# A change to a kernel

A Trainium2 kernel in raw Bass. Each change is traced through the code before it is run; then its result is given, and at the end why.

## The inputs

From the reference program:

~~~python
D_MODEL = 1024
BATCH = 1
SEQ = 256
DEPTH = 2
GRID_W = 64
CTX_LEN = 256
D_FF = ((8 * D_MODEL // 3 + 255) // 256) * 256
HALF_STEP = 0.5
N_MOD = 9
RMS_EPS = 1e-6
NEG_INF = -1e30
CONV_CH = D_MODEL // 4
CONV_K = 3
POOL_CH = D_MODEL // 4
POOL_WINDOWS = (2, 4, 8, 16)
POOL_GROUP = POOL_CH // 4
NA_HEAD_DIM = 64
NA_CH = D_MODEL // 2
NA_HEADS = NA_CH // NA_HEAD_DIM
NA_KH_MAX = 8
NA_KW = 16
NA_QC = 16
NA_KB = NA_QC + NA_KW - 1
D_MIX = CONV_CH + POOL_CH + NA_CH
OFF_B = CONV_CH
OFF_C = 2 * CONV_CH
OFF_P = 3 * CONV_CH
OFF_Q = 3 * CONV_CH + POOL_CH
OFF_K = OFF_Q + NA_CH
OFF_V = OFF_K + NA_CH
D_IN = OFF_V + NA_CH
HEAD_DIM = 64
SWA_Q_HEADS = 8
SWA_KV_HEADS = 2
SWA_WINDOW = 128
SB_HEADS = 8
SB_Q_BLOCK = 128
MOBA_HEADS = 8
MOBA_BLOCK = 256
MOBA_TOPK = 3
MOBA_Q_CHUNK = 16
BRANCH_WIDTH = 512
N_BRANCHES = 3
D_FF_2 = 2816
CONV_WIDTH = 3
ROPE_THETA = 10000.0
D_IN_2 = sum(IN_SIZES)
_drawn_inputs = setup_inputs
def setup_inputs(seed=0):
    out = dict(first_inputs(seed))
    for name, value in second_inputs(seed + 1).items():
        if name != "x":
            out[name + "_2"] = value
    return out
def setup_inputs(seed=0):
    import zlib
    import numpy as np
    out = dict(_drawn_inputs(seed))
    spreads = {}
    factors = {'b_mod': 2.696,
     'norm_g': 3.592,
     'rpb': 8.0,
     'norm_mix_2': 3.762,
     'sinks_2': 7.261,
     'norm_ffn_2': 2.798,
     'conv_b_2': 5.707,
     'norm_final_2': 2.822}
    for name, (base, spread) in spreads.items():
        noise = np.random.default_rng([zlib.crc32(name.encode()), seed]).standard_normal(out[name].shape)
        drawn = base * np.exp(spread * noise) if base else spread * noise
        out[name] = __import__('jax').numpy.asarray(drawn.astype(out[name].dtype))
    for name, factor in factors.items():
        out[name] = (out[name] * factor).astype(out[name].dtype)
    return out
~~~

## The kernel

This version passes the check below. Parts that the changes do not touch are left out, as marked.

~~~python
import concourse.bass as bass
from concourse import mybir
from contextlib import ExitStack
import numpy as np
F32 = mybir.dt.float32
F32R = mybir.dt.float32r
ALU = mybir.AluOpType
ACT = mybir.ActivationFunctionType
AX = mybir.AxisListType
P = 128
D = 1024
KD = D // P
S = 256
DEPTH = 2
DFF = 2816
FT = DFF // P
THIRDS = (8, 8, 6)
EPS = 1e-6
# ... lines 19 to 22 left out
N_QKV = 30
N_GATE = 24
SWA_TILES = 6
Y_HI = (0, 1, 16, 17, 8, 9, 10, 11)
Y_LO = (2, 3, 18, 19, 12, 13, 14, 15)
Y_ORDER = (4, 5, 6, 0, 1, 2, 3, 7)
Y_JOINT = 3
JOINT = 3
SLOTS = 4
# ... lines 32 to 65 left out
        lo, hi = np.clip(t - w // 2, 0, S), np.clip(t + w - w // 2, 0, S)
# ... lines 67 to 77 left out
        self.kind, self.n, self.k, self.width, self.source, self.start = kind, n, k, width, source, start
        self.more = more
        self.quads = more.get("quads", False)
        self.stride = 4
def build_program(nc, x, c, ctx, c_ctx, w_mod, b_mod, norm_g, ffn_w_in, ffn_w_out, w_in, conv_w, pool_w,
                  pool_scale, rpb, w_out, final_g, norm_mix_2, w_in_2, b_gate_2, sinks_2, w_branch_2,
                  w_out_2, norm_ffn_2, w_up_2, conv_w_2, conv_b_2, w_down_2, norm_final_2, consts, out):
    K = 1024
    base = 17 * K
    region = {}
# ... lines 88 to 90 left out
        region[name] = at
        at += size
    top = [at]
    def fixed(name, shape, dt, offset):
        return nc.alloc_sbuf_tensor_at(name, shape, dt, offset=offset)
    def small(name, shape, dt=F32):
        t = fixed(name, shape, dt, top[0])
        top[0] += (int(np.prod(shape[1:])) * 4 + 31) // 32 * 32
        return t
    X = fixed("X", [P, KD, 512], F32, region["x"])
    H_hi = fixed("H_hi", [P, KD, 512], F32R, region["h"])
# ... lines 102 to 104 left out
    U = fixed("U", [P, N_IN, 512], F32, region["g"])
    U_r = fixed("U_r", [P, N_IN, 512], F32R, region["g"])
    T1 = fixed("T1", [P, KD, 512], F32, region["g"])
# ... lines 108 to 116 left out
    quad_first = [fixed("quad_first0", [P, KD, QUAD], F32, region["h"]), fixed("quad_first1", [P, KD, QUAD], F32, region["h"] + 16 * K),
                  fixed("quad_first2", [P, KD, QUAD], F32, region["g"] + 24 * K)]
    X2 = fixed("X2", [P, KD, S], F32, region["x"] + 24 * K)
    gates = fixed("gates", [P, N_GATE, S], F32, region["x"])
    H2_hi = fixed("H2_hi", [P, KD, S], F32R, region["x"] + 32 * K)
# ... lines 122 to 128 stand in the diff
    O_lo = fixed("O_lo", [P, 12, S], F32R, region["mod"] + 12 * K)
    tokens_out = fixed("tokens_out", [P, 2, D], F32, region["g"] + 16 * K)
    raw = fixed("raw", [P, SLOTS, 1024], F32, region["raw"])
    w_hi = fixed("w_hi", [P, SLOTS, 1024], F32R, region["hi"])
# ... lines 133 to 138 left out
    sq = fixed("sq", [P, 2, 512], F32, region["scr"] + 8 * K)
# ... lines 140 to 142 left out
    sb_e = [fixed(f"sb_e{j}", [P, 2, 384], F32, region["scr"] + 12 * K if j == 3 else region["g"] + (30 + 3 * j) * K)
            for j in range(4)]
    k_swap = fixed("k_swap", [P, S], F32, region["bias"] + 8 * K)
    rope_t = fixed("rope_t", [P, 2, S], F32, region["bias"] + 9 * K)
# ... lines 147 to 152 stand in the diff
    neg_max = small("neg_max", [P, 16])
    row_sum = small("row_sum", [P, 16])
    row_inv = small("row_inv", [P, 16])
    sink = small("sink", [P, DEPTH * 8])
# ... lines 157 to 176 left out
    n_row_tiles = (n_rows + P - 1) // P
# ... lines 178 to 190 left out
    def vec(name, index, n=1):
        i = vec_at[name] + index
        return vecs[:, bass.ds(i, n)] if not isinstance(i, int) else vecs[:, i:i + n]
# ... lines 194 to 197 left out
    psum = nc.alloc_psum_tensor("psum", [P, 8, 512], F32)
    bank = [psum[:, b, :] for b in range(8)]
    STAT = bank[4]
# ... lines 201 to 203 left out
    def sem(name):
        return nc.alloc_semaphore(name)
# ... lines 206 to 215 left out
    acc_done = sem("acc_done")
    acc_free = sem("acc_free")
# ... lines 218 to 223 left out
    mod_ready = sem("mod_ready")
# ... lines 225 to 231 left out
    sq_done = sem("sq_done")
    sq_added = sem("sq_added")
    stat_done = sem("stat_done")
    rms_done = sem("rms_done")
# ... lines 236 to 241 stand in the diff
    h_lo_done = sem("h_lo_done")
    memset_done = sem("memset_done")
    init_t = sem("init_t")
    init_copy = sem("init_copy")
# ... lines 246 to 282 left out
    final_mul = sem("final_mul")
# ... lines 284 to 286 left out
    plan = []
# ... lines 288 to 290 left out
    splits = [0]
    GLU_TILES = 2 * DEPTH * FT
    def gemm(kind, n, k, width, source, **more):
        ph = Phase(kind, n, k, width, source, units[0], **more)
        ph.g0 = hidden[0]
        ph.gm0 = hidden[0] - GLU_TILES
        ph.h0 = splits[0] - KD
        if kind == "branch":
            ph.merge0 = 8 * ph.more["layer"]
            ph.h0 = splits[0]
            splits[0] += KD
        if kind in ("glu", "conv_glu"):
            hidden[0] += n // 2
        if ph.quads:
# ... lines 305 to 319 stand in the diff
            plan.append(("mod_read", (0, "scale")))
        plan.append(("norm", nm))
        n_norm[0] += 1
# ... lines 323 to 340 left out
    def ffn(width, w1, w2, seg, stats, conv_layer=None, quads_at=(), then_read={}):
# ... lines 342 to 349 left out
    for layer in range(DEPTH):
# ... lines 351 to 369 left out
        width = S if last else 512
# ... lines 371 to 376 left out
        plan.append(("attend", attend))
        attend["after"] = gemm("residual", KD, KD, width, plain_source(w_out[layer]), seg=layer * 3 + 1, stats=True,
                               moving="y", norm_next=n_norm[0], attend=attend)
        norm("mod", width=width, seg=layer * 3 + 2)
# ... lines 381 to 389 stand in the diff
        plan.append(("attend", dict(block=2, layer=layer, streams=1, fill=fill)))
        br = w_branch_2[layer]
# ... lines 392 to 394 left out
        gemm("residual", KD, KD, S, plain_source(w_out_2[layer]), seg=None, stats=True, moving="merged",
             norm_next=n_norm[0])
        norm("plain", gain=("norm_ffn", layer * KD))
        ffn(S, w_up_2[layer], w_down_2[layer], None, True, conv_layer=layer)
# ... lines 399 to 416 left out
        return dict(n=n, what=what, pair=pair, qt=qt, layer=layer, c0=4 * (n % 4), masked=counts["masked"],
                    swa=counts["swa"], inv=counts["inv"], first=False)
# ... lines 419 to 430 left out
        two, layer = at_["streams"] == 2, at_["layer"]
# ... lines 432 to 470 left out
        layer = at_["layer"]
# ... lines 472 to 505 left out
    for kind, ph in plan:
# ... lines 507 to 517 left out
        for what, arg in ph["items"]:
# ... lines 519 to 557 left out
    for kind, ph in plan:
# ... lines 559 to 579 left out
        ph = at_["fill"]
# ... lines 581 to 585 left out
        what, hp = j["what"], j["pair"]
# ... lines 587 to 592 left out
    def quad_weights(q0, i, half):
        if isinstance(i, int):
            layer, col = (q0 + i) // LAYER_QUADS, (q0 + i) % LAYER_QUADS * QUAD
        else:
# ... lines 597 to 602 stand in the diff
            return None
        if m == "g":
            return g_lo_done, ph.more["hidden_end"] - ph.k + k + 1
        return h_lo_done, ph.h0 + k + 1
# ... lines 607 to 619 left out
    def moving_of(ph):
        m = ph.more.get("moving", "h")
        if ph.kind in ("glu",) or (m == "h" and ph.more.get("dst") == "U"):
            return H_hi, H_lo
        if m == "g":
            return (G_hi, G_lo) if ph.more["seg"] is not None else (G2_hi, G2_lo)
        return H2_hi, H2_lo
# ... lines 627 to 655 left out
        for kind, ph in plan:
# ... lines 657 to 682 left out
    def _(act):
        def split_ahead(ph, u, i):
            t = ph.start + u + AHEAD + ph.stride * i
            slot = (ph.start + u + AHEAD) % SLOTS
            if isinstance(t, int) and t >= total:
                return
            act.wait_ge(raw_in[slot], 16 * ((ph.start + u + AHEAD) // SLOTS + 1) + 16 // SLOTS * ph.stride * i)
            at_least(act, acc_done, t - 3)
            act.activation(w_hi[:, slot, :], raw[:, slot, :], ACT.Copy).then_inc(hi_done, 1)
        act.wait_ge(init_copy, 1)
        act.wait_ge(memset_done, 3)
        for s, name in enumerate(("c", "c_ctx")):
# ... lines 695 to 700 stand in the diff
        def act_quads():
# ... lines 702 to 726 stand in the diff
                    b = (ph.start + v) % 4
                    if k == "glu":
                        step_end = ph.start + ph.stride * (i + 1)
                        if v < 2:
                            act.wait_ge(acc_done, t + 1)
                            at_least(act, acc_free, step_end - ph.stride - 2 + 2 * v)
                            act.activation(sil[:, v, 0:width], bank[b][:, 0:width], ACT.Silu).then_inc(silu_done, 1)
                        else:
                            act.wait_ge(acc_free, step_end + 2 * (v - 3))
                            act.activation(G_hi[:, 2 * i + v - 2, 0:width], g32[:, v - 2, 0:width],
                                           ACT.Copy).then_inc(g_hi_done, 1)
                    elif k == "conv_glu":
                        layer, third = ph.more["layer"], ph.more["third"]
                        if u < 2 and not first:
                            hidden_hi(ph, i - 1, u)
                        f = (0 if u < 2 else FT) + third * 8 + 2 * i + u % 2
                        g = ph.g0 + 2 * i + u % 2
                        if u == 1:
# ... lines 745 to 751 stand in the diff
                        else:
                            at_least(act, g_lo_done, g - 1)
                            dst = g32
                        act.activation(dst[:, u % 2, 0:S], bank[b][:, 0:S], ACT.Identity,
                                       scale=vec("conv_w_2", (layer * 3 + 2) * 2 * FT + f),
                                       bias=vec("conv_b_2", layer * 2 * FT + f)).then_inc(conv0_done, 1)
                    elif k == "branch" and i == 2:
                        for e in range(2):
                            f = 2 * u + e
                            act.wait_ge(merge_step, ph.merge0 + 4 + u + 1)
                            ins = act.activation(H2_hi[:, f, :], merged[:, f, :], ACT.Copy)
                        ins.then_inc(h_hi_done, 2)
            n4, left = phase_steps(ph)
# ... lines 765 to 776 left out
        def hidden_hi(ph, i, e):
            act.wait_ge(g_mul_done, ph.gm0 + 2 * i + e + 1)
            act.activation(G2_hi[:, 2 * i + e, :], g32[:, e, 0:S], ACT.Copy).then_inc(g_hi_done, 1)
        def silu_conv(ph, i, e):
            act.wait_ge(acc_free, ph.start + 4 * i + e + 1)
# ... lines 782 to 791 stand in the diff
                seg = nm["seg"]
                for k in range(KD):
                    act.wait_ge(n_mul, nm["a0"] + k + 1)
                    for s in range(width // S):
# ... lines 796 to 810 stand in the diff
            for j in range(2):
                act.activation(U[:, 4 + j, 0:w], U[:, j, 0:w], ACT.Copy,
                               scale=vec("conv_w", (layer * 3 + 1) * 2 + j)).then_inc(mix_act, 1)
        def act_pooled(mx):
            layer = mx["layer"]
            for s in range(mx["streams"]):
                act.wait_ge(mix_pe, mx["pe0"] + 2 * s + 2)
                for j in range(2):
                    act.activation(U[:, 6 + j, s * S:s * S + S], bank[4 + s][:, j * S:j * S + S], ACT.Copy,
                                   scale=vec("pool_scale", layer * 2 + j)).then_inc(mix_act, 1)
        def act_unit(at_, q, part, parts):
# ... lines 822 to 824 left out
            if part == parts - 1:
                f = ph.more["tiles"][q]
                width = ph.more["widths"][q]
                src = bank[q % 2][:, 0:width]
# ... lines 829 to 833 left out
                else:
                    act.activation(gates[:, f - N_QKV, :], src, ACT.Identity,
                                   bias=vec("b_gate", at_["layer"] * N_GATE + f - N_QKV)).then_inc(acc_free, 1)
# ... lines 837 to 901 left out
        for kind, ph in plan:
# ... lines 903 to 915 left out
    def _(dve):
        def split_ahead(ph, u, i):
            t = ph.start + u + AHEAD + ph.stride * i
            slot = (ph.start + u + AHEAD) % SLOTS
            if isinstance(t, int) and t >= total:
                return
            dve.wait_ge(hi_done, t + 1)
            dve.tensor_tensor(w_lo[:, slot, :], raw[:, slot, :], w_hi[:, slot, :].bitcast(F32),
                              ALU.subtract).then_inc(lo_done, 1)
        def dve_vectors(tile):
            dve.wait_ge(init_t, tile + 1)
            used = min(P, n_rows - tile * P)
            dve.tensor_copy(vecs[:, tile * P:tile * P + used], bank[4 + tile % 2][:, 0:used]).then_inc(init_copy, 1)
        def dve_tokens():
            for tile in range(1, n_row_tiles):
                dve_vectors(tile)
            for f in range(KD):
# ... lines 933 to 938 stand in the diff
            dve.tensor_copy(mod_rows[:, :], bank[5][:, :]).then_inc(quad_rows, 1)
        def quad_sums(q):
            flat = modv[:, :, :, :, :].rearrange("p g a k s -> p (g a k s)")
            dst = flat[:, bass.ds(8 * q, 8)].rearrange("p (u s) -> p u s", s=2)
            src = bank[7][:, :].rearrange("p (u j r) -> p u r j", j=4, r=32)[:, :, 0:2, :]
            dve.wait_ge(quad_turned, q + 1)
            dve.tensor_reduce(dst, src, AX.X, ALU.add).then_inc(quad_summed, 1)
# ... lines 946 to 955 left out
        def dve_mod(seg, part):
            layer, i = seg // 3, seg % 3
            a0, a1 = (0, 2) if part == "scale" else (2, 3)
            n = (a1 - a0) * KD
            dst = modv[:, seg, a0:a1, :, :].rearrange("p a k s -> p (a k) s")
            dve.wait_ge(quad_summed, 6 * seg + 2 * a1)
            for s in range(2):
                ins = dve.tensor_tensor(dst[:, :, s], dst[:, :, s], vec("b_mod", layer * 72 + i * 24 + a0 * KD, n), ALU.add)
# ... lines 964 to 967 left out
            if part == "scale":
                for s in range(2):
                    ins = dve.scalar_tensor_tensor(modv[:, seg, 1, :, s], modv[:, seg, 1, :, s], 1.0,
                                                   vec("norm_g", layer * 24 + i * 8, KD), ALU.add, ALU.mult)
# ... lines 972 to 987 stand in the diff
                        if v >= 2:
                            g = ph.g0 + 2 * i + v - 2
                            dve.wait_ge(acc_done, t + 1)
                            dve.wait_ge(silu_done, g + 1)
                            at_least(dve, g_lo_done, g - 1)
                            dve.tensor_tensor(g32[:, v - 2, 0:width], bank[b][:, 0:width], sil[:, v - 2, 0:width],
                                              ALU.mult).then_inc(acc_free, 2)
                    elif k == "conv_glu":
                        layer, third = ph.more["layer"], ph.more["third"]
# ... lines 997 to 1002 stand in the diff
                                                 ALU.mult, ALU.add).then_inc(conv1_done, 1)
                        dve.wait_ge(conv1_done, m + 1)
                        dve.scalar_tensor_tensor(dst[:, 2:S], bank[b][:, 0:S - 2],
                                                 vec("conv_w_2", layer * 3 * 2 * FT + f), dst[:, 2:S],
                                                 ALU.mult, ALU.add).then_inc(acc_free, 1)
                        if u >= 2:
                            dve.wait_ge(acc_free, t + 1)
# ... lines 1010 to 1012 left out
                    elif k == "residual":
                        f = 4 * i + u
                        dve.wait_ge(acc_done, t + 1)
                        if ph.more["seg"] is None:
                            dve.tensor_tensor(X2[:, f, :], bank[b][:, 0:S], X2[:, f, :], ALU.add).then_inc(acc_free, 1)
                        else:
                            for s in range(width // S):
                                cols = slice(s * S, s * S + S)
                                ins = dve.scalar_tensor_tensor(X[:, f, cols], bank[b][:, cols],
# ... lines 1022 to 1032 stand in the diff
                    elif k == "branch":
                        g = gates[:, 8 * i + 2 * u:8 * i + 2 * u + 2, :].rearrange("p f t -> p (f t)")
                        m = merged[:, 2 * u:2 * u + 2, :].rearrange("p f t -> p (f t)")
                        tmp = sil[:, u % 2, :]
                        dve.wait_ge(gate_done, 3 * ph.more["layer"] + i + 1)
                        dve.wait_ge(acc_done, t + 1)
                        if i == 0:
                            dve.tensor_tensor(m, bank[b][:, :], g, ALU.mult).then_inc(acc_free, 1)
                        else:
                            dve.tensor_tensor(tmp, bank[b][:, :], g, ALU.mult).then_inc(acc_free, 1)
                            dve.wait_ge(acc_free, t + 1)
                            dve.tensor_tensor(m, m, tmp, ALU.add).then_inc(merge_step, 1)
# ... lines 1045 to 1049 left out
            n4, left = phase_steps(ph)
            if k == "branch":
                for i in range(n4):
                    step(i, i == 0, i == n4 - 1)
            else:
# ... lines 1055 to 1089 stand in the diff
            dve.wait_ge(acc_free, mx["unit_of"][5])
            dve.tensor_tensor(U[:, 0:2, 0:w], U[:, 4:6, 0:w], U[:, 0:2, 0:w], ALU.mult).then_inc(mix_dve, 1)
            for j in range(2):
# ... lines 1093 to 1095 left out
                dve.scalar_tensor_tensor(y[:, :, 1:S], z[:, :, 0:S - 1], vec("conv_w", layer * 6 + j), y[:, :, 1:S],
                                         ALU.mult, ALU.add).then_inc(mix_dve, 1)
                dve.wait_ge(mix_dve, d0 + 2 * j + 2)
                dve.scalar_tensor_tensor(y[:, :, 0:S - 1], z[:, :, 1:S], vec("conv_w", layer * 6 + 4 + j), y[:, :, 0:S - 1],
                                         ALU.mult, ALU.add).then_inc(mix_dve, 1)
# ... lines 1101 to 1110 left out
        def dve_pooled(mx):
            w = mx["streams"] * S
            dve.wait_ge(mix_act, mx["act0"] + 2 + 2 * mx["streams"])
            src = U[:, 6:8, 0:w]
# ... lines 1115 to 1263 left out
                    dve_conv_out(at_["mixed"])
                elif what == "pooled":
                    dve_pooled(at_["mixed"])
# ... lines 1267 to 1278 stand in the diff
                dve_norm(ph)
            elif kind == "attend":
                dve_attend(ph)
        for q in range(4):
            dve.wait_ge(final_t, q + 1)
            tb, fh = q // 2, q % 2
            dve.tensor_copy(tokens_out[:, tb, fh * 512:fh * 512 + 512], bank[q][:, :]).then_inc(final_copy, 1)
    @blk.gpsimd
# ... lines 1287 to 1292 stand in the diff
        def pool_w_load(layer):
            for g in range(4):
                lo = HD * (g % 2)
                pool.dma_start(pool_bd[lo:lo + HD, g // 2, lo:lo + HD], pool_w[layer, g]).then_inc(s_small, 16)
        def bias_load(layer):
            for b in range(2):
                for h in range(8):
                    src = bass.AP(tensor=rpb.tensor, offset=rpb[layer, h].offset + (5 - b) * 31 - 48,
                                  ap=[[1, 64], [31, 6], [1, 64]])
                    pool.dma_start(bias_t[64 * b:64 * b + 64, h, :, :], src).then_inc(s_bias, 16)
# ... lines 1303 to 1305 left out
        def square_sum(r, width):
            at_least(pool, stat_done, r)
            for k in range(1, KD - 1):
                pool.wait_ge(sq_done, KD * r + k + 1)
                if k > 1:
                    pool.wait_ge(sq_added, (KD - 2) * r + k - 1)
                pool.tensor_tensor(sq_sum[:, 0:width], sq[:, 0, 0:width] if k == 1 else sq_sum[:, 0:width],
                                   sq[:, k % 2, 0:width], ALU.add).then_inc(sq_added, 1)
        def pool_gemm(ph):
            k, width = ph.kind, ph.width
            if k in ("glu", "conv_glu"):
                hi, lo = (G_hi, G_lo) if k == "glu" else (G2_hi, G2_lo)
                def step(i, first, last):
                    for e in range(2):
                        g = ph.g0 + 2 * i + e
                        pool.wait_ge(g_hi_done, g + 1)
                        pool.tensor_tensor(lo[:, 2 * i + e, 0:width], g32[:, e, 0:width],
# ... lines 1323 to 1329 stand in the diff
                        f = 2 * u + e
                        pool.wait_ge(h_hi_done, ph.h0 + 2 * u + 2)
                        pool.tensor_tensor(H2_lo[:, f, :], merged[:, f, :], H2_hi[:, f, :].bitcast(F32),
                                           ALU.subtract).then_inc(h_lo_done, 1)
        def pool_mixers(mx):
            streams = mx["streams"]
            n = [mx["pool0"]]
            def step(ins):
                ins.then_inc(mix_pool, 1)
                n[0] += 1
                pool.wait_ge(mix_pool, n[0])
            pool.wait_ge(acc_free, mx["unit_of"][7])
            pool.wait_ge(s_tables, 16)
            for s in range(streams):
# ... lines 1344 to 1348 left out
                src, dst = pool_a, pool_b
                for g, (left, right, lo_, hi_) in enumerate(((1, 0, 1, 280), (1, 1, 2, 279), (2, 2, 4, 277), (4, 4, 8, 272))):
# ... lines 1351 to 1355 left out
                    src, dst = dst, src
                step(pool.tensor_tensor(pool_c[:, s, :, :], pool_c[:, s, :, :], U[:, 6:8, a:a + S], ALU.subtract))
                assert n[0] == mx["q_pool"][s]
        def pool_rope(r):
            w, t0 = len(r["tiles"]), r["tiles"][0]
            cos = table("cos").unsqueeze(1).to_broadcast([P, w, S])
            pool.wait_ge(rope_pe, r["r"] + 1)
# ... lines 1363 to 1376 stand in the diff
            elif kind == "gemm" and ph.kind != "fill":
                pool_gemm(ph)
            elif kind == "norm":
# ... lines 1380 to 1394 left out
    def _(pe):
# ... lines 1396 to 1443 left out
        def y_product(ph, o, slot, k, start, stop):
            wh, wl = (w[:, slot, k * P:k * P + P] for w in (w_hi, w_lo))
            xh, xl = U_r[:, Y_HI[k], 0:ph.width], U_r[:, Y_LO[k], 0:ph.width]
            pe.matmul(o[:, 0:ph.width], wh, xh, start=start, stop=False)
# ... lines 1448 to 1462 stand in the diff
                    v = u
                    b_w = b
# ... lines 1465 to 1468 left out
                    joint = first and ph.kind != "branch" and moving_wait(ph, 0) and m in ("h", "g", "merged")
                    if joint and u == 0:
                        pe.wait_ge(lo_done, t + JOINT)
                        if m == "g":
                            pe.wait_ge(acc_free, ph.start - (2 if ph.more["seg"] is not None else 1))
# ... lines 1474 to 1476 left out
                                    [(v, k) for k in range(kk - 2, kk) for v in range(JOINT)]
                        else:
# ... lines 1479 to 1485 stand in the diff
                            pe.matmul(o, wh, xh[:, k, 0:width], start=k == 0, stop=False)
                            pe.matmul(o, wl, xh[:, k, 0:width], start=False, stop=False)
                            ins = pe.matmul(o, wh, xl[:, k, 0:width], start=False, stop=k == kk - 1)
                            if k == kk - 1:
                                ins.then_inc(acc_done, 1)
# ... lines 1491 to 1501 left out
                    if ph.kind == "branch":
                        for half in range(2):
                            for k in range(kk):
# ... lines 1505 to 1509 left out
                                ins = pe.matmul(o, wh, xl[:, 4 * i + k, :], start=False, stop=k == kk - 1)
                    elif m == "y":
                        for k in range(kk):
# ... lines 1513 to 1519 stand in the diff
                            pe.matmul(o, wh, xh[:, k, 0:width], start=k == 0, stop=False)
                            pe.matmul(o, wl, xh[:, k, 0:width], start=False, stop=False)
                            ins = pe.matmul(o, wh, xl[:, k, 0:width], start=False, stop=k == kk - 1)
                    ins.then_inc(acc_done, 1)
            n4, left = phase_steps(ph)
# ... lines 1525 to 1537 stand in the diff
            for tb in range(width // P):
                pe.matmul(STAT[:, tb:tb + 1], sq_sum[:, tb * P:tb * P + P], ones[:, 0:1], start=tb == 0, stop=False)
            pe.wait_ge(sq_done, KD * (r + 1))
            for tb in range(width // P):
# ... lines 1542 to 1551 stand in the diff
                for q in range(4):
                    tb, fh = q // 2, q % 2
                    pe.wait_ge(final_mul, KD + KD)
# ... lines 1555 to 1566 left out
        def pe_mix_step(at_, k):
# ... lines 1568 to 1574 left out
            first, last = k == Y_ORDER[0], k == Y_ORDER[-1]
# ... lines 1576 to 1757 left out
        for kind, ph in plan:
# ... lines 1759 to 1789 left out
~~~

## The check

Each version is built for the chip and then run in the instruction-level simulator with its race detector on. The run must end, and the outputs must be finite and agree with the reference within bounds. A version can fail by a data race, a semaphore race, a deadlock, NaN or inf, wrong values, a read of memory that it has not written, or a refusal by the build. The simulator fills memory that was never written with NaN and refuses most reads of bytes that still belong to an earlier tile.

## Change 1, to the kernel above

~~~diff
--- before.py
+++ after.py
@@ -122,7 +122,10 @@
     H2_lo = fixed("H2_lo", [P, KD, S], F32R, region["x"] + 40 * K)
     U2 = fixed("U2", [P, N_QKV, S], F32, region["g"])
     merged = fixed("merged", [P, KD, S], F32, region["g"] + 30 * K)
-    T2 = fixed("T2", [P, KD, S], F32, region["g"])
+    T2 = fixed("T2", [P, KD, S], F32, region["g"] + 30 * K)
+    XG_hi = fixed("XG_hi", [P, KD, S], F32R, region["mod"])
+    XG_lo = fixed("XG_lo", [P, KD, S], F32R, region["mod"] + 8 * K)
+    spread_copy = fixed("spread_copy", [P, S], F32, region["bias"] + 10 * K)
     G2_hi = fixed("G2_hi", [P, 8, S], F32R, region["g"])
     G2_lo = fixed("G2_lo", [P, 8, S], F32R, region["g"] + 8 * K)
     O_hi = fixed("O_hi", [P, 12, S], F32R, region["mod"])
@@ -147,6 +150,8 @@
     const = small("const", [P, CONSTS.shape[1]])
     ones = small("ones", [P, P])
     eps = small("eps", [P, 1])
+    eps2 = small("eps2", [P, 1])
+    gain2 = small("gain2", [P, KD])
     rstd_tok = small("rstd_tok", [P, 4])
     warm = small("warm", [P, 5 + 8 * DEPTH])
     modv = small("modv", [P, 6, 3, KD, 2])
@@ -236,6 +241,12 @@
     rstd_done = sem("rstd_done")
     diag_done = sem("diag_done")
     rstd_spread = sem("rstd_spread")
+    xg_hi = sem("xg_hi")
+    xg_lo = sem("xg_lo")
+    gain_done = sem("gain_done")
+    stat_mixed = sem("stat_mixed")
+    rs_done = sem("rs_done")
+    rs_copied = sem("rs_copied")
     n_mul = sem("n_mul")
     n_aff = sem("n_aff")
     h_hi_done = sem("h_hi_done")
@@ -305,15 +316,28 @@
             ph.quad0 = quads[0]
             quads[0] += n // 4
         units[0] += n
+        if plan and plan[-1][0] == "norm" and plan[-1][1]["kind"] in ("plain", "double"):
+            ph.more["raw_first"] = nm = plan[-1][1]
+            nm["next"] = ph
         plan.append(("gemm", ph))
         return ph
     n_norm = [0]
     affines = [0]
+    shifts = [0]
+    raws = [0]
+    rs_count = [0]
     def norm(kind, **more):
-        nm = dict(kind=kind, r=n_norm[0], h0=splits[0], a0=affines[0], **more)
-        if kind in ("mod", "plain"):
+        nm = dict(kind=kind, r=n_norm[0], h0=splits[0], a0=affines[0], f0=shifts[0], x0=raws[0], rs0=rs_count[0], **more)
+        if kind != "final":
             splits[0] += KD
             affines[0] += KD
+            if kind == "mod":
+                shifts[0] += KD
+            else:
+                raws[0] += KD
+                rs_count[0] += 4 * (more["gain"][0] == "norm_ffn")
+                before = [ph for what, ph in plan if what == "gemm"][-1]
+                before.more["raw_split"] = nm
         plan.append(("norm_stats", nm))
         if more.get("ahead"):
             plan.append(("quads", None))
@@ -381,9 +405,8 @@
         ffn(width, ffn_w_in[layer, 1], ffn_w_out[layer, 1], layer * 3 + 2, True,
             quads_at=() if last else (("glu", 0), ("glu", 1), ("glu", 2)),
             then_read={} if last else {0: ((2, "gate"),), 2: ((3, "scale"), (3, "gate"))})
-    norm("renorm", gain=("final_g", 0))
     for layer in range(DEPTH):
-        norm("plain", gain=("norm_mix", layer * KD))
+        norm("double" if layer == 0 else "plain", gain=("norm_mix", layer * KD))
         gemm("store", SWA_TILES, KD, S, plain_source(w_in_2[layer]), moving="h", dst="U2", f0=0)
         fill = gemm("fill", N_QKV - SWA_TILES + N_GATE, KD, S, plain_source(w_in_2[layer], SWA_TILES * P), moving="h", dst="U2",
                     tiles=tuple(range(SWA_TILES, N_QKV + N_GATE)), widths=(S,) * (N_QKV - SWA_TILES + N_GATE), layer=layer)
@@ -597,6 +620,14 @@
             layer = (q0 + 1) // LAYER_QUADS
             col = (q0 - layer * LAYER_QUADS) * QUAD + i * QUAD
         return kpc(w_mod[layer])[:, 4 * half:4 * half + 4, bass.ds(col, QUAD)]
+    def gain_of(nm, k):
+        if nm["kind"] == "double":
+            return gain2[:, k:k + 1]
+        return vec(nm["gain"][0], nm["gain"][1] + k)
+    def spread_of(nm):
+        return STAT[:, S:2 * S] if nm["kind"] == "double" else STAT[:, 0:S]
+    def stat_width(nm):
+        return 512 if nm["kind"] == "double" else nm.get("width", S)
     def moving_wait(ph, k):
         m = ph.more.get("moving", "h")
         if ph.kind == "branch" or m == "y":
@@ -695,6 +726,7 @@
             ins = act.activation(c_pad[:, :, s], vec(name, 0, KD), ACT.Silu)
         ins.then_inc(c_ready, 1)
         def act_tokens():
+            act.activation(warm[:, 0:1], eps[:, 0:1], ACT.Sqrt)
             for f in range(KD):
                 act.wait_ge(init_copy, f + n_row_tiles + 1)
                 square(0, f, X[:, f, :])
@@ -702,25 +734,37 @@
             for t in range(AHEAD):
                 act.wait_ge(raw_in[t], 16)
                 act.activation(w_hi[:, t, :], raw[:, t, :], ACT.Copy).then_inc(hi_done, 1)
-        def square(r, k, src):
+        def square(r, k, src, gain=None):
             if isinstance(k, int):
                 at_least(act, sq_added, (KD - 2) * r + (k - 2 if k > 2 else k // 2))
                 if k == 1:
                     at_least(act, stat_done, r)
             else:
                 act.wait_ge(sq_added, k + (KD - 2) * r - 2)
-            act.activation(sq[:, k % 2, 0:src.shape[-1]], src, ACT.Square).then_inc(sq_done, 1)
+            ins = act.activation(sq[:, k % 2, 0:src.shape[-1]], src, ACT.Square)
+            if gain is not None:
+                ins = act.activation(sq[:, k % 2, S:2 * S], src, ACT.Square, scale=gain)
+            ins.then_inc(sq_done, 1)
         def act_gemm(ph):
             k = ph.kind
             squares = k == "residual" and ph.more["stats"]
             def square_after(f):
                 act.wait_ge(acc_free, ph.start + f + 1)
-                square(ph.more["norm_next"], f, X[:, f, 0:ph.width] if ph.more["seg"] is not None else X2[:, f, :])
+                src = X[:, f, 0:ph.width] if ph.more["seg"] is not None else X2[:, f, :]
+                nm = ph.more.get("raw_split")
+                square(ph.more["norm_next"], f, src, vec("final_g", f) if nm and nm["kind"] == "double" else None)
+                if nm:
+                    if nm["kind"] == "double":
+                        act.wait_ge(gain_done, 1)
+                    act.activation(XG_hi[:, f, :], src, ACT.Copy, scale=gain_of(nm, f)).then_inc(xg_hi, 1)
             width = ph.width
+            if squares:
+                act.activation(warm[:, ph.more["norm_next"]:ph.more["norm_next"] + 1], eps[:, 0:1], ACT.Sqrt)
             def step(i, first, last, n_units=ph.stride):
                 for u in range(n_units):
                     t = ph.start + u + ph.stride * i
-                    split_ahead(ph, u, i)
+                    if not (first and u == 0 and "raw_first" in ph.more):
+                        split_ahead(ph, u, i)
                     if squares and not (first and u == 0):
                         square_after(4 * i + u - 1)
                     v = u
@@ -745,7 +789,10 @@
                             silu_conv(ph, i, 0)
                         if u == 2:
                             silu_conv(ph, i, 1)
-                        act.wait_ge(acc_done, t + 1)
+                        if first and "raw_first" in ph.more:
+                            act.wait_ge(rs_done, ph.more["raw_first"]["rs0"] + u + 1)
+                        else:
+                            act.wait_ge(acc_done, t + 1)
                         if u < 2:
                             at_least(act, g_mul_done, g - GLU_TILES - 1)
                             dst = sil
@@ -782,10 +829,14 @@
             act.activation(sil[:, e, 0:S], sil[:, e, 0:S], ACT.Silu).then_inc(silu_done, 1)
         def act_norm_stats(nm):
             r, width = nm["r"], nm.get("width", S)
-            act.activation(warm[:, r:r + 1], eps[:, 0:1], ACT.Sqrt)
+            if "next" in nm:
+                split_ahead(nm["next"], 0, 0)
             act.wait_ge(stat_done, r + 1)
-            act.activation(rstd_tok[:, 0:width // P], STAT[:, 0:width // P], ACT.Sqrt, scale=1.0 / D, bias=eps[:, 0:1]) \
-               .then_inc(rms_done, 1)
+            ins = act.activation(rstd_tok[:, 0:width // P], STAT[:, 0:width // P], ACT.Sqrt, scale=1.0 / D, bias=eps[:, 0:1])
+            if nm["kind"] == "double":
+                act.wait_ge(stat_mixed, 1)
+                ins = act.activation(rstd_tok[:, 2:4], rstd_tok[:, 2:4], ACT.Sqrt, scale=1.0 / D, bias=eps2[:, 0:1])
+            ins.then_inc(rms_done, 1)
         def act_norm(nm):
             r, width = nm["r"], nm.get("width", S)
             if nm["kind"] == "mod":
@@ -796,15 +847,10 @@
                         ins = act.activation(T1[:, k, s * S:s * S + S], T1[:, k, s * S:s * S + S], ACT.Identity,
                                              scale=modv[:, seg, 1, k, s:s + 1], bias=modv[:, seg, 0, k, s:s + 1])
                     ins.then_inc(n_aff, 1)
-            elif nm["kind"] == "plain":
-                name, at0 = nm["gain"]
+            elif nm["kind"] in ("plain", "double"):
                 for k in range(KD):
                     act.wait_ge(n_mul, nm["a0"] + k + 1)
-                    act.activation(T2[:, k, :], T2[:, k, :], ACT.Copy, scale=vec(name, at0 + k)).then_inc(n_aff, 1)
-            elif nm["kind"] == "renorm":
-                for k in range(KD):
-                    act.wait_ge(final_mul, k + 1)
-                    square(r + 1, k, X2[:, k, :])
+                    act.activation(H2_hi[:, k, :], T2[:, k, :], ACT.Copy).then_inc(h_hi_done, 1)
         def act_conv(mx):
             layer, w = mx["layer"], mx["streams"] * S
             act.wait_ge(mix_dve, mx["dve0"] + 1)
@@ -933,6 +979,9 @@
                 dve.wait_ge(init_t, n_row_tiles + f + 1)
                 dve.tensor_copy(X[:, f, :], bank[f % 4][:, :]).then_inc(init_copy, 1)
         dve_vectors(0)
+        def dve_gains():
+            dve.wait_ge(init_copy, n_row_tiles)
+            dve.tensor_tensor(gain2[:, :], vec("final_g", 0, KD), vec("norm_mix", 0, KD), ALU.mult).then_inc(gain_done, 1)
         def quad_to_rows(q):
             dve.wait_ge(quad_pe, 2 * q + 2)
             at_least(dve, quad_turned, q)
@@ -972,16 +1021,41 @@
             elif i != 1:
                 ins = dve.tensor_scalar(modv[:, seg, 2, :, :], modv[:, seg, 2, :, :], 0.5, None, ALU.mult)
             ins.then_inc(mod_ready, 1)
+        def m_of(ph):
+            return ph.more.get("moving", "h")
+        def spread_raw(ph, u):
+            nm = ph.more["raw_first"]
+            o = bank[(ph.start + u) % 4][:, 0:S]
+            dve.wait_ge(acc_done, ph.start + u + 1)
+            dve.tensor_tensor(o, o, spread_copy[:, :], ALU.mult).then_inc(rs_done, 1)
+        def raw_low(ph, f):
+            nm = ph.more["raw_split"]
+            src = X[:, f, 0:S] if nm["kind"] == "double" else X2[:, f, :]
+            dve.wait_ge(xg_hi, nm["x0"] + f + 1)
+            if nm["kind"] == "double":
+                dve.wait_ge(gain_done, 1)
+            dve.scalar_tensor_tensor(XG_lo[:, f, :], src, gain_of(nm, f), XG_hi[:, f, :].bitcast(F32), ALU.mult, ALU.subtract) \
+               .then_inc(xg_lo, 1)
         def dve_gemm(ph):
             k, width = ph.kind, ph.width
+            nm_first = ph.more.get("raw_first")
+            if nm_first:
+                dve.wait_ge(rs_copied, nm_first["x0"] // KD + 1)
             if k == "residual":
                 dve.wait_ge(acc_free, ph.start)
+                if m_of(ph) == "merged":
+                    dve.wait_ge(final_mul, KD)
                 if ph.more["seg"] is not None:
                     dve.wait_ge(mod_ready, 2 * ph.more["seg"] + 2)
             def step(i, first, last, n_units=ph.stride):
+                raw = first and nm_first is not None
+                if raw and k == "conv_glu":
+                    for u in range(3):
+                        spread_raw(ph, u)
                 for u in range(n_units):
                     t = ph.start + u + ph.stride * i
-                    split_ahead(ph, u, i)
+                    if not (raw and u == 0):
+                        split_ahead(ph, u, i)
                     v = u
                     b = (ph.start + v) % 4
                     if k == "glu":
@@ -997,6 +1071,8 @@
                         f = (0 if u < 2 else FT) + third * 8 + 2 * i + u % 2
                         dst = (sil if u < 2 else g32)[:, u % 2, 0:S]
                         m = 2 * ph.gm0 + 4 * i + u
+                        if raw and u == 3:
+                            spread_raw(ph, u)
                         dve.wait_ge(conv0_done, m + 1)
                         dve.scalar_tensor_tensor(dst[:, 1:S], bank[b][:, 0:S - 1],
                                                  vec("conv_w_2", (layer * 3 + 1) * 2 * FT + f), dst[:, 1:S],
@@ -1022,11 +1098,15 @@
                                                                modv[:, ph.more["seg"], 2, f, s:s + 1], X[:, f, cols],
                                                                ALU.mult, ALU.add)
                             ins.then_inc(acc_free, 1)
+                        if "raw_split" in ph.more and not (first and u == 0):
+                            raw_low(ph, f - 1)
                     elif k == "store":
                         f = ph.more["f0"] + 4 * i + u
                         dst = U if ph.more["dst"] == "U" else U2
                         dve.wait_ge(acc_done, t + 1)
-                        if first and ph.more.get("scale_first"):
+                        if raw:
+                            dve.tensor_tensor(dst[:, f, 0:width], bank[b][:, 0:width], spread_copy[:, :], ALU.mult).then_inc(acc_free, 1)
+                        elif first and ph.more.get("scale_first"):
                             dve.tensor_scalar(dst[:, f, 0:width], bank[b][:, 0:width], SCALE, None, ALU.mult).then_inc(acc_free, 1)
                         else:
                             dve.tensor_copy(dst[:, f, 0:width], bank[b][:, 0:width]).then_inc(acc_free, 1)
@@ -1055,35 +1135,53 @@
                 repeat(dve, n4, step)
             if left:
                 step(n4, False, True, left)
+            if "raw_split" in ph.more:
+                raw_low(ph, KD - 1)
         def dve_norm_stats(nm):
-            r, width, kind = nm["r"], nm.get("width", S), nm["kind"]
+            r, width = nm["r"], stat_width(nm)
+            if "next" in nm:
+                split_ahead(nm["next"], 0, 0)
+            if nm["kind"] == "double":
+                dve.wait_ge(stat_done, r + 1)
+                dve.tensor_scalar(rstd_tok[:, 2:4], STAT[:, 0:2], EPS, None, ALU.mult).then_inc(rstd_done, 1)
+                dve.wait_ge(rstd_done, r + 1)
+                dve.tensor_tensor(rstd_tok[:, 2:4], rstd_tok[:, 2:4], STAT[:, 2:4], ALU.add).then_inc(stat_mixed, 1)
+            doubled = 1 if "double" in seen_kinds or nm["kind"] == "double" else 0
+            seen_kinds.append(nm["kind"])
             dve.wait_ge(rms_done, r + 1)
             dve.reciprocal(rstd_tok[:, 0:width // P], rstd_tok[:, 0:width // P]).then_inc(rstd_done, 1)
-            dve.wait_ge(rstd_done, r + 1)
+            dve.wait_ge(rstd_done, r + 1 + doubled)
             for tb in range(width // P):
                 ins = dve.tensor_scalar(rstd_diag[:, tb, :], ident, rstd_tok[:, tb:tb + 1], None, ALU.mult)
             ins.then_inc(diag_done, 1)
         def dve_norm(nm):
             r, width, kind = nm["r"], nm.get("width", S), nm["kind"]
             dve.wait_ge(rstd_spread, r + 1)
-            if kind in ("mod", "plain"):
-                src, dst, hi = (X, T1, H_hi) if kind == "mod" else (X2, T2, H2_hi)
-                if kind == "mod":
-                    dve.wait_ge(mod_ready, 2 * nm["seg"] + 1)
-                m0 = nm["a0"]
+            if kind == "mod":
+                dve.wait_ge(mod_ready, 2 * nm["seg"] + 1)
+                m0 = nm["f0"]
                 for k in range(KD + 2):
                     if k < KD:
-                        dve.tensor_tensor(dst[:, k, 0:width], src[:, k, 0:width], STAT[:, 0:width], ALU.mult) \
+                        dve.tensor_tensor(T1[:, k, 0:width], X[:, k, 0:width], STAT[:, 0:width], ALU.mult) \
                            .then_inc(n_mul, 1)
                     if k >= 2:
                         dve.wait_ge(n_aff, m0 + k - 1)
-                        dve.tensor_copy(hi[:, k - 2, 0:width], dst[:, k - 2, 0:width]).then_inc(h_hi_done, 1)
-            else:
+                        dve.tensor_copy(H_hi[:, k - 2, 0:width], T1[:, k - 2, 0:width]).then_inc(h_hi_done, 1)
+            elif kind == "final":
                 name, at0 = nm["gain"]
                 for k in range(KD):
-                    src, dst = (X, X2) if kind == "renorm" else (X2, T2)
-                    dve.scalar_tensor_tensor(dst[:, k, :], src[:, k, 0:S], vec(name, at0 + k), STAT[:, 0:S],
+                    dve.scalar_tensor_tensor(T2[:, k, :], X2[:, k, :], vec(name, at0 + k), STAT[:, 0:S],
                                              ALU.mult, ALU.mult).then_inc(final_mul, 1)
+            else:
+                dve.tensor_copy(spread_copy[:, :], spread_of(nm)).then_inc(rs_copied, 1)
+                for k in range(KD):
+                    src = X[:, k, 0:S] if kind == "double" else X2[:, k, :]
+                    dve.scalar_tensor_tensor(T2[:, k, :], src, gain_of(nm, k), spread_of(nm), ALU.mult, ALU.mult).then_inc(n_mul, 1)
+        def dve_renorm():
+            for k in range(KD):
+                dve.scalar_tensor_tensor(X2[:, k, :], X[:, k, 0:S], vec("final_g", k), STAT[:, 0:S],
+                                         ALU.mult, ALU.mult).then_inc(final_mul, 1)
+        seen_kinds = []
         def dve_conv_in(mx):
             layer, streams = mx["layer"], mx["streams"]
             w, d0 = streams * S, mx["dve0"]
@@ -1267,12 +1365,15 @@
         for kind, ph in plan:
             if kind == "tokens":
                 dve_tokens()
+                dve_gains()
             elif kind == "quads":
                 dve_quads()
             elif kind == "mod_read":
                 dve_mod(*ph)
             elif kind == "gemm" and ph.kind != "fill":
                 dve_gemm(ph)
+                if "raw_first" in ph.more and ph.more["raw_first"]["kind"] == "double":
+                    dve_renorm()
             elif kind == "norm_stats":
                 dve_norm_stats(ph)
             elif kind == "norm":
@@ -1287,6 +1388,7 @@
     def _(pool):
         pool.memset(ones[:, :], 1.0)
         pool.memset(eps[:, :], EPS)
+        pool.memset(eps2[:, :], EPS * EPS)
         pool.memset(c_pad[:, :, :], 0.0)
         pool.memset(pool_bd[:, :, :], 0.0).then_inc(memset_done, 3)
         pool.dma_start(sink[:, :], sinks_2.rearrange("l h -> (l h)").partition_broadcast(P)).then_inc(s_small, 16)
@@ -1323,7 +1425,8 @@
                                            hi[:, 2 * i + e, 0:width].bitcast(F32), ALU.subtract).then_inc(g_lo_done, 1)
                 repeat(pool, phase_steps(ph)[0], step)
             elif k == "residual" and ph.more["stats"]:
-                square_sum(ph.more["norm_next"], width)
+                nm = ph.more.get("raw_split")
+                square_sum(ph.more["norm_next"], stat_width(nm) if nm else width)
             elif k == "branch":
                 for u in range(4):
                     for e in range(2):
@@ -1363,14 +1466,12 @@
             pool.tensor_tensor(U2[:, t0:t0 + w, :], U2[:, t0:t0 + w, :], cos, ALU.mult).then_inc(rope_pool, 1)
         def pool_norm(nm):
             kind, width = nm["kind"], nm.get("width", S)
-            if kind in ("mod", "plain"):
+            if kind != "final":
                 src, hi, lo = (T1, H_hi, H_lo) if kind == "mod" else (T2, H2_hi, H2_lo)
                 for k in range(KD):
                     pool.wait_ge(h_hi_done, nm["h0"] + k + 1)
                     pool.tensor_tensor(lo[:, k, 0:width], src[:, k, 0:width], hi[:, k, 0:width].bitcast(F32),
                                        ALU.subtract).then_inc(h_lo_done, 1)
-            elif kind == "renorm":
-                square_sum(nm["r"] + 1, S)
         for kind, ph in plan:
             if kind == "tokens":
                 square_sum(0, 512)
@@ -1448,15 +1549,18 @@
             pe.matmul(o[:, 0:ph.width], wl, xh, start=False, stop=False)
             return pe.matmul(o[:, 0:ph.width], wh, xl, start=False, stop=stop)
         def pe_gemm(ph):
-            if ph.kind == "branch":
-                xh, xl = O_hi, O_lo
-            elif ph.more.get("moving") != "y":
-                xh, xl = moving_of(ph)
             width, kk = ph.width, ph.k
             m = ph.more.get("moving", "h")
             if ph.kind == "branch":
                 pe.wait_ge(o_done, ph.more["outs"])
             def step(i, first, last, n_units=ph.stride):
+                raw = ph.more.get("raw_first") if first else None
+                if ph.kind == "branch":
+                    xh, xl = O_hi, O_lo
+                elif raw:
+                    xh, xl = XG_hi, XG_lo
+                elif m != "y":
+                    xh, xl = moving_of(ph)
                 for u in range(n_units):
                     t = ph.start + u + ph.stride * i
                     b = (ph.start + u) % 4
@@ -1479,7 +1583,13 @@
                             at_least(pe, acc_free, ph.start - (1 if m == "merged" else 0))
                             order = [(v, k) for k in range(kk) for v in range(JOINT)]
                         for v, k in order:
-                            if v == 0:
+                            if raw and v == 0:
+                                if k == 2:
+                                    pe_stats(raw)
+                                if k == 5:
+                                    pe_spread(raw)
+                                pe.wait_ge(xg_lo, raw["x0"] + k + 1)
+                            elif v == 0:
                                 pe.wait_ge(*moving_wait(ph, k))
                             wh, wl = (w[:, (b + v) % 4, k * P:k * P + P] for w in (w_hi, w_lo))
                             o = bank[(b + v) % 4][:, 0:width]
@@ -1513,7 +1623,7 @@
                             ins = y_product(ph, bank[b], b_w, k, k == 0, k == kk - 1)
                     else:
                         for k in range(kk):
-                            if first and v == 0 and moving_wait(ph, k):
+                            if v == 0 and (first and moving_wait(ph, k) or after_raw(ph, i)):
                                 pe.wait_ge(*moving_wait(ph, k))
                             wh, wl = w_hi[:, b_w, k * P:k * P + P], w_lo[:, b_w, k * P:k * P + P]
                             o = bank[b][:, 0:width]
@@ -1525,13 +1635,20 @@
             if ph.kind == "branch":
                 for i in range(n4):
                     step(i, i == 0, i == n4 - 1)
+            elif "raw_first" in ph.more and n4 > 2:
+                step(0, True, False)
+                step(1, False, False)
+                with pe.Fori(2, n4) as i:
+                    step(i, False, False)
             else:
                 repeat(pe, n4, step)
             if left:
                 step(n4, False, True, left)
+        def after_raw(ph, i):
+            return "raw_first" in ph.more and isinstance(i, int) and i == 1
         spread_read = []
-        def pe_norm_stats(nm):
-            r, width = nm["r"], nm.get("width", S)
+        def pe_stats(nm):
+            r, width = nm["r"], stat_width(nm)
             if spread_read:
                 pe.wait_ge(*spread_read[-1])
             pe.wait_ge(sq_added, (KD - 2) * (r + 1))
@@ -1542,10 +1659,19 @@
                 ins = pe.matmul(STAT[:, tb:tb + 1], sq[:, 1, tb * P:tb * P + P], ones[:, 0:1], start=False,
                                 stop=tb == width // P - 1)
             ins.then_inc(stat_done, 1)
+        def pe_spread(nm):
+            r, width = nm["r"], stat_width(nm)
             pe.wait_ge(diag_done, r + 1)
             pe.matmul(STAT[:, 0:width], ones[:, :], rstd_diag[:, 0:width // P, :], start=True, stop=True) \
               .then_inc(rstd_spread, 1)
-            spread_read.append((n_mul, nm["a0"] + KD) if nm["kind"] in ("mod", "plain") else (final_mul, KD))
+            if nm["kind"] == "mod":
+                spread_read.append((n_mul, nm["a0"] + KD))
+            elif nm["kind"] != "final":
+                spread_read.append((acc_free, nm["next"].start + 4))
+        def pe_norm_stats(nm):
+            if "next" not in nm:
+                pe_stats(nm)
+                pe_spread(nm)
         def pe_norm(nm):
             if nm["kind"] == "final":
                 pe.wait_ge(acc_free, total)
~~~

### Trace

1. Hunks in order.
- `T2` moves to `g + 30K`; new `XG_hi`/`XG_lo` at `mod` and `mod + 8K`; `spread_copy` at `bias + 10K`.
- New `eps2`, `gain2` and six semaphores.
- `gemm` and `norm` bookkeeping: `raw_first`, `raw_split`, `next`, `f0`, `x0`, `rs0`. The renorm norm goes and "double" appears.
- ACT: Sqrt warm-ups move, `square` gains a second half, XG split, early `split_ahead`, `rs_done` wait, second sqrt, `H2_hi` copy.
- DVE: `dve_gains`, `spread_raw`, `raw_low`, mixed statistic, `spread_copy`, late `dve_renorm`.
- Pool: `eps2` memset, wider `square_sum`, renorm branch removed.
- PE: raw first step with statistics inside it, `h_lo_done` wait at step 1, later STAT guard.

2. Placement. `T2` is 8 x 256 x 4 = 8 KiB, `g+30K` to `g+38K`, the bytes of `merged` and of `sb_e`. `U2` has 30 tiles of 1 KiB and ends at `g+30K`, so the store may write `U2` while Pool still reads `T2`. `G2_hi`/`G2_lo` end at `g+16K`, and `tokens_out` covers `g+16K..24K`. For norm_ffn, `merged` was last read while making H2 for the residual, and `dve_norm` waits on `rstd_spread`, which PE issues after that residual. No live overlap there.

3. XG covers `mod..mod+16K`, over `O_hi` and part of `O_lo`. At norm_ffn, ACT writes `XG_hi` after `acc_free` of a residual unit, and PE finished the branch products, the readers of O, before that unit. At layer 1 norm_mix, XG is written during the ffn residual and O is written later, in attention.

4. `spread_copy` is `bias+10K..11K`; `rope_t` is 2 KiB at `bias+9K`, so the second half coincides. Could rope destroy the factors? The store reads `spread_copy` only in its first four units, on DVE; rope needs the stored tiles. Conv_glu's use falls after attention. Lifetimes are separate.

5. Formula of "double". With A = sum x² and B = sum (gx)², the old two norms give r1·r2 = 1/sqrt(B/D + eps·A/D + eps²). DVE forms `EPS*STAT[:,0:2] + STAT[:,2:4]`; ACT applies `scale=1.0/D` and `bias=eps2`, with `EPS * EPS` in it. `gain2` is final_g·norm_mix. The factor is right; columns 0:2 keep r1 for `dve_renorm`. The 512 STAT columns fill one bank exactly.

6. Squares. For the last residual, the width is 256, halves 0:256 and 256:512 of `sq` are written, and only the second ACT instruction increments; the Trainium skill's PSUM page gives ScalarE a strict FIFO queue, matching the use of one final increment. Pool adds `stat_width(nm)` = 512 columns. Slot reuse waits on `sq_added`, and slot 1 at k=1 also waits on `stat_done`. All halves are written before PE reads them.

7. Counters. `x0` is 0, 8, 16, 24, so `x0 // KD + 1` is 1, 2, 3, 4 for `rs_copied`. `rs0` rises by 4 only for norm_ffn: 0, then 4. Only mod norms increment `n_aff`, counted by `f0`; `n_mul` rises in mod, plain and double, counted by `a0`. At double, `tensor_scalar` brings `rstd_done` to r+1 and the reciprocal to r+2; `doubled` supplies the extra one then and afterwards. `final_mul` is 8 from `dve_renorm` and 16 at the end, as `KD + KD` expects.

8. Does the raw step deadlock? PE joint order: k outer, three units inner. At k=2, `pe_stats` needs all squares, done in the residual without this PE step. At k=5, `diag_done` needs ACT and DVE norm_stats. Their added `split_ahead` waits on `acc_done` around `ph.start`, already reached by the residual, and DVE waits on ACT's `hi_done`. No wait needs a product from the raw step. In the residual, `raw_low(f-1)` needs `xg_hi`, which needs `acc_free` for f-1, already incremented.

9. Conv_glu raw step. DVE scales banks for u=0..2 after `acc_done`, incrementing `rs_done`; ACT reads u after `rs0+u+1`. At u=3, ACT issues `split_ahead` and then waits; DVE's own `split_ahead` finds that `hi_done` and goes to `spread_raw(ph, 3)`. ACT's `silu_conv(ph,i,1)` at u=2 needs `acc_free` from DVE u=1, which precedes. DVE's later reads wait `conv0_done`, hence after ACT's read of the scaled bank. The circle does not form.

10. H2 after the raw step. Unit u=3 uses XG, all eight slices already awaited. The store of 6 units runs `step(1, False, True, 2)`, where `after_raw` waits `h_lo_done` for each k at u=0. Conv_glu with 16 units peels steps 0 and 1, then `Fori(2, n4)`. Every H2 read is behind the waits.

11. Is `gain2` written before use? `dve_gains` waits `init_copy >= n_row_tiles`, covering the vec tiles; readers wait `gain_done`. `eps2` precedes the memset increment that ACT awaits. Operands: each added DVE instruction takes at most one PSUM tensor, since `spread_copy` is SBUF; `XG_lo` has an SBUF source.

12. STAT. At double, ACT and DVE both wait `stat_done` and then read bank 4. The Trainium skill's PSUM page says read against read on a bank and quadrant collides on the chip. Whether the simulator counts two reads is not shown; the data have no writer between. PE writes the spread only after `diag_done`, behind both reads.

13. `dve_renorm` reads STAT after the six store units, whereas the guard `next.start + 4` is earlier. The next `pe_stats` needs squares of X2 after the merged residual, which waits `final_mul, KD`; that closes statistics. Rope or attention writing bank 4 meanwhile would race; its lines are left out. X itself, 16 KiB under `gates`, is written by late fill units; their waits are largely left out too.

14. X2 is disjoint from X and H2, and its first addition waits `final_mul`. The forecast is a pass, with the two STAT reads of steps 12 and 13 as remaining doubt. The riskiest new access is late `dve_renorm`: the printed line closing its X2 use is `dve.wait_ge(final_mul, KD)`, and its STAT use against statistics closes through that same line.

Verdict before the run: it passes the check (chance of passing: 66 in 100).

### Result

The version failed with a data race.

~~~text
PsumBankConflict: PSUM bank conflict (core 0): Activation READ(psum) and the earlier DVE READ(psum) both use PSUM bank 4, partitions 0-31, and nothing orders them: the earlier instruction is DVE instruction #1056 and engine Activation is only synchronized with DVE instructions through #1052.
Prior Instruction I-8636 : DVE TensorScalarPtr wait:S[stat_done]>=7 out=[dt.float32@rstd_tok_108_set+2:[[4, 128], [1, 2]]] in=[dt.float32@psum_set+2048:[[4096, 128], [1, 2]], 0.000001] op0=AluOpType.mult reverse0=False op1=AluOpType.bypass reverse1=False apply_transpose=False is_tensor_scalar_addr=False is_scalar_tensor_tensor=False is_tensor_tensor_scan=False negate_second_output=False  update:S[rstd_done]++1
Current Instruction I-4121 : ACT Activation wait:S[stat_done]>=7 out=[dt.float32@rstd_tok_108_set:[[4, 128], [1, 2]]] in=[dt.float32@psum_set+2048:[[4096, 128], [1, 2]], dt.float32@eps_105_set:[[1, 128], [1, 1]], 0.0009765625, 0] func=ActivationFunctionType.Sqrt 
~~~

## Trying a fix

Step 12 found this pair: Activation I-4121 and DVE I-8636 share `stat_done>=7` and read bank 4. ACT must wait for `stat_mixed`, after both DVE reads. Step 13's late `dve_renorm` reads may be likewise unordered against later PE work; a `final_mul` wait after the store supplies that order.

~~~diff
--- before.py
+++ after.py
@@ -833,7 +833,8 @@
                 split_ahead(nm["next"], 0, 0)
             act.wait_ge(stat_done, r + 1)
+            if nm["kind"] == "double":
+                act.wait_ge(stat_mixed, 1)
             ins = act.activation(rstd_tok[:, 0:width // P], STAT[:, 0:width // P], ACT.Sqrt, scale=1.0 / D, bias=eps[:, 0:1])
             if nm["kind"] == "double":
-                act.wait_ge(stat_mixed, 1)
                 ins = act.activation(rstd_tok[:, 2:4], rstd_tok[:, 2:4], ACT.Sqrt, scale=1.0 / D, bias=eps2[:, 0:1])
             ins.then_inc(rms_done, 1)
@@ -1645,4 +1646,6 @@
             if left:
                 step(n4, False, True, left)
+            if ph.more.get("raw_first", {}).get("kind") == "double":
+                pe.wait_ge(final_mul, KD)
         def after_raw(ph, i):
             return "raw_first" in ph.more and isinstance(i, int) and i == 1
~~~

`stat_mixed` follows both DVE reads, and neither depends on the ACT square roots, so the moved wait cannot form a circle. `final_mul` reaches `KD` after the store, whose PE units are already issued, so the second wait should end too. It also orders bank 4 and the gates behind the renorm through PE. The remaining risk is a fault hidden behind the first, in attention lines that are left out; a pass is more likely than not. Chance of passing: 69 in 100.

The patched version passed the check.

The pass confirms that the moved `stat_mixed` wait cures the reported conflict; the patched version was not run on a chip. The `final_mul` wait on PE adds more order than the message calls for, and no run tested it alone. "likewise unordered against later PE work" is a guess at left-out attention lines. That the wait puts the gates behind the renorm also rests on waits of ACT that are left out. The patch gives up overlap of ACT's first square root with DVE's mixing, and of later PE work with the renorm.

## Why change 1 failed

The deciding rule is on the Trainium skill's PSUM page: two engines on one bank and quadrant at once collide, reads against reads included. Before the change ACT alone read the statistics; DVE waited on `rms_done` and then worked in SBUF until the spread. DVE's second read, `STAT[:, 2:4]`, was as unordered with ACT as the first; one wait covers both. A chip would be exposed too: overlapping reads raise `PSUM_COLLISION` and can return wrong values; whether these short reads overlap there is not shown.

The trace in hindsight. Step 12 is the one that went wrong. It found the exact pair, then left it open with "Whether the simulator counts two reads is not shown" and "the data have no writer between". That treated the hazard as one that needs a writer. The result counts two reads of one PSUM bank as a conflict, and the page it cited says the same of the chip. The position of `act.wait_ge(stat_mixed, 1)`, below the first activation, showed that this wait did not order the pair.

Step 14 therefore ranked the risk wrongly and named the late `dve_renorm` as the riskiest access. The message does not concern that access. The patched version puts a PE wait behind it, so its pass does not settle whether step 13's doubt was a fault. The counts that bear on the fault hold on recount: `stat_done>=7` in the message is `r + 1` with r = 6, and the extra `rstd_done` increment in step 7 belongs to the DVE read that the message names.

To carry over. When a change gives a second engine an access to a PSUM bank that another engine also accesses, check that waits order the two wherever they share a quadrant. This holds for two reads as well, since reads of one bank and quadrant collide when they overlap in time.
